# A change to a kernel

A Trainium2 kernel in raw Bass. Each change is traced through the code before it is run; then its result is given, and at the end why.

## The inputs

From the reference program:

~~~python
D_MODEL = 1024
BATCH = 1
SEQ = 256
DEPTH = 2
MIX_WIDTH = D_MODEL
A_HEADS = 8
A_HEAD_DIM = 64
IDX_HEADS = 8
IDX_DIM = 64
TOPK_MAX = 256
Q_BLOCK = 128
B_HEADS = 4
B_KEY_DIM = 64
B_VAL_DIM = 128
GATE_RANK = 16
GATE_TAU = 16.0
CHUNK = 64
D_FF = 2816
N_EXPERTS = 8
TOP_K_EXPERTS = 2
MOE_BLOCK = 256
N_DENSE = (DEPTH + 1) // 2
N_MOE = DEPTH // 2
DN_ALPHA = (2 * DEPTH) ** 0.25
DN_BETA = (8 * DEPTH) ** -0.25
NORM_EPS = 1e-5
A_Q_W = A_HEADS * A_HEAD_DIM
A_K_W = A_HEAD_DIM
A_V_W = A_HEAD_DIM
I_Q_W = IDX_HEADS * IDX_DIM
I_K_W = IDX_DIM
I_W_W = IDX_HEADS
B_Q_W = B_HEADS * B_KEY_DIM
B_K_W = B_HEADS * B_KEY_DIM
B_V_W = B_HEADS * B_VAL_DIM
B_G_W = B_HEADS * B_VAL_DIM
B_A_W = GATE_RANK
SEG_WIDTHS = (A_Q_W, A_K_W, A_V_W, I_Q_W, I_K_W, I_W_W, B_Q_W, B_K_W, B_V_W, B_G_W, B_A_W)
VALUE_SEGS = (2, 8)
PROJ_WIDTH = A_Q_W + A_K_W + A_V_W + I_Q_W + I_K_W + I_W_W + B_Q_W + B_K_W + B_V_W + B_G_W + B_A_W
kernel_name = 'hybrid_dsa_gla_deepnorm_moe'
def setup_inputs(seed: int = 0) -> dict:
    key = jax.random.key(seed)
    ks = jax.random.split(key, 20)
    f32 = jnp.float32
    nrm = lambda k, shape: jax.random.normal(k, shape, f32)
    col_scale = jnp.concatenate([
        jnp.full((w,), DN_BETA if i in VALUE_SEGS else 1.0, f32) for i, w in enumerate(SEG_WIDTHS)])
    return {
        'x': nrm(ks[0], (BATCH, SEQ, D_MODEL)),
        'c': nrm(ks[1], (BATCH, D_MODEL)),
        'w_in': nrm(ks[2], (DEPTH, D_MODEL, PROJ_WIDTH)) * (D_MODEL ** -0.5) * col_scale,
        'w_a2': nrm(ks[3], (DEPTH, GATE_RANK, B_HEADS * B_KEY_DIM)) * (GATE_RANK ** -0.5),
        'b_a': 0.1 * nrm(ks[4], (DEPTH, B_HEADS * B_KEY_DIM)),
        'gla_norm_g': 1.0 + 0.1 * nrm(ks[5], (DEPTH, B_VAL_DIM)),
        'w_out': nrm(ks[6], (DEPTH, MIX_WIDTH, D_MODEL)) * (MIX_WIDTH ** -0.5) * DN_BETA,
        'w_mod': nrm(ks[7], (DEPTH, D_MODEL, 6 * D_MODEL)) * (D_MODEL ** -0.5) * 0.1,
        'b_mod': 0.01 * nrm(ks[8], (DEPTH, 6 * D_MODEL)),
        'ln_g': 1.0 + 0.1 * nrm(ks[9], (DEPTH, 2, D_MODEL)),
        'ln_b': 0.02 * nrm(ks[10], (DEPTH, 2, D_MODEL)),
        'ffn_w_gate': nrm(ks[11], (N_DENSE, D_MODEL, D_FF)) * (D_MODEL ** -0.5),
        'ffn_w_up': nrm(ks[12], (N_DENSE, D_MODEL, D_FF)) * (D_MODEL ** -0.5),
        'ffn_w_down': nrm(ks[13], (N_DENSE, D_FF, D_MODEL)) * (D_FF ** -0.5) * DN_BETA,
        'w_router': nrm(ks[14], (N_MOE, D_MODEL, N_EXPERTS)) * (D_MODEL ** -0.5),
        'b_router': 0.01 * nrm(ks[15], (N_MOE, N_EXPERTS)),
        'moe_w_gate': nrm(ks[16], (N_MOE, N_EXPERTS, D_MODEL, D_FF)) * (D_MODEL ** -0.5),
        'moe_w_up': nrm(ks[17], (N_MOE, N_EXPERTS, D_MODEL, D_FF)) * (D_MODEL ** -0.5),
        'moe_w_down': nrm(ks[18], (N_MOE, N_EXPERTS, D_FF, D_MODEL)) * (D_FF ** -0.5) * DN_BETA,
    }
def setup_inputs(seed=0):
    import zlib
    import numpy as np
    out = dict(_drawn_inputs(seed))
    spreads = {}
    factors = {'b_a': 4.067, 'b_mod': 2.701, 'b_router': 21.744}
    for name, (base, spread) in spreads.items():
        noise = np.random.default_rng([zlib.crc32(name.encode()), seed]).standard_normal(out[name].shape)
        drawn = base * np.exp(spread * noise) if base else spread * noise
        out[name] = __import__('jax').numpy.asarray(drawn.astype(out[name].dtype))
    for name, factor in factors.items():
        out[name] = (out[name] * factor).astype(out[name].dtype)
    return out
~~~

## The kernel

This version passes the check below. Parts that the changes do not touch are left out, as marked.

~~~python
from contextlib import ExitStack
import concourse.bass as bass
from concourse import mybir
F32 = mybir.dt.float32
F32R = mybir.dt.float32r
I32 = mybir.dt.int32
ALU = mybir.AluOpType
ACT = mybir.ActivationFunctionType
AX = mybir.AxisListType
P = 128
D = 1024
KT = D // P
T = 256
TT = T // P
DEPTH = 2
# ... lines 16 to 23 left out
NE = 8
# ... lines 25 to 27 left out
WMAX = 1024
NRAW, NHIGH = 10, 5
GU_AT, DOWN_AT = (None, 0, 12, 24), (8, 20, 32)
PER_EXPERT, FIRST = 35, 8
PER_PAIR = 2 * PER_EXPERT
FREE = 4
LAST1, LAST2 = NE // 2 - 1, NE - 1
# ... lines 35 to 45 left out
W_IN_UNITS = [(IQ, 256), (IQ + 256, 256), (IK, 72), (AQ, 256), (AQ + 256, 256), (AK, 128), (BQ, 256),
              (BK, 256), (BA, RANK), (BV, 256), (BV + 256, 256), (BG, 256), (BG + 256, 256)]
NIN = len(W_IN_UNITS)
# ... lines 49 to 56 left out
def hybrid_decoder(nc, x, c, w_in, w_a2, b_a, gla_norm_g, w_out, w_mod, b_mod, ln_g, ln_b,
# ... lines 58 to 60 left out
    with ctx:
# ... lines 62 to 73 left out
        x_sb = place("x_sb", [P, TT, D])
# ... lines 75 to 77 left out
        hfull = place("hfull", [P, KT, T])
        ycat_at = top[0]
        ycat = place("ycat", [P, TT, D])
        rows_at = top[0]
        g_row = place("g_row", [P, D])
# ... lines 83 to 89 left out
        ones = place("ones", [P, T])
# ... lines 91 to 94 left out
        ident = place("ident", [P, P])
# ... lines 96 to 103 left out
        modT = place("modT", [P, DEPTH * 48])
# ... lines 105 to 120 left out
        wr = place("wr", [P, KT, NE])
        br_row = place("br_row", [P, NE])
# ... lines 123 to 178 left out
        npass_f = place("npass_f", [P, 4])
        npass_i = place("npass_i", [P, 2], I32)
# ... lines 181 to 184 left out
        mod_acc = [place(f"mod_acc{i}", [P, D]) for i in range(2)]
        assert top[0] <= 229344, top[0]
        mod_ring = [[place(f"mod_row{l}{i}", [P, D], at=(ycat_at if i >= 2 else hfull_at if l else hidT_at) + 4 * D * (i % 2))
# ... lines 188 to 191 left out
        raw_w = [place(f"raw_w{i}", [P, 2, WMAX], at=raw_at[i]) for i in range(NRAW)]
        low_w = [place(f"low_w{i}", [P, 2, WMAX], F32R, at=raw_at[i]) for i in range(NRAW)]
        one_P = place("one_P", [P, TT, 2, P], F32R, at=over + 40 * 1024)
        high_w = [place(f"high_w{i}", [P, 2, WMAX], F32R, at=high_at[i]) for i in range(NHIGH)]
        heT_H = place("heT_H", [P, KT, P], F32R, at=hidT_at)
        heT_L = place("heT_L", [P, KT, P], F32R, at=hidT_at + 4096)
        he = place("he", [P, WMAX], at=hidT_at + 8192)
        score, dsel, prob, relu = [score0, score1], [dsel0, dsel1], [prob0, prob1], [relu_a, relu_b]
        xH0 = place("xH0", [P, D], F32R, at=rows_at)
        xH1 = place("xH1", [P, D], F32R, at=rows_at + 4096)
# ... lines 202 to 207 stand in the diff
            return tokens[:, 4 * i:4 * i + 4, :].rearrange("p a b -> p (a b)").rearrange("p (k n) -> p k n", k=KT)
        xgH = [half(hT_H, i) for i in range(2)]
        xgL = [half(hT_L, i) for i in range(2)]
        gate3_row = mod_acc[1]
        bank = [ctx.enter_context(nc.psum_tensor(f"bank{i}", [P, 512], F32)) for i in range(8)]
        s = {}
        for name in """const x_ld stage_ld stage2_ld small_ld rows_ld wa2_ld pads stageT cols_rd cact mod_sum row_rd mod_ps modT x_ln xT_ps hfull hT_H hT_L
            gdiag g_ps g_row wH wL proj evac idx_ps relu idxacc dve_chain act_chain pool_chain z_ps az decay
# ... lines 216 to 222 stand in the diff
        row_ld = [sem(f"s_row_ld{i}") for i in range(4)]
        w_ld = [sem(f"s_w_ld{i}") for i in range(2)]
        f_ld = {k: [sem(f"s_f_ld_{k}{i}") for i in range(2)] for k in "gud"}
        m_ld = [sem(f"s_m_ld{i}") for i in range(NRAW)]
# ... lines 227 to 255 left out
        def _(sp):
            for k in range(KT):
                sp.dma_start(mod_first[:, k, :], w_mod[0, k * P:(k + 1) * P, 0:2 * D]).then_inc(mod_ld[k], 16)
                if k >= KT - TT:
                    t = k - (KT - TT)
                    sp.dma_start(x_sb[:, t, :], x[0, t * P:(t + 1) * P, :]).then_inc(s["x_ld"], 16)
            def load_mod_rows(rows):
                for n in rows:
# ... lines 264 to 268 left out
                    if n == ROWS_L0:
                        sp.wait_ge(s["hT_L"], 4)
                        sp.wait_ge(s["g_ps"], 4)
                        sp.wait_ge(s["x_ln"], 2)
# ... lines 273 to 308 left out
            def slot_free(pr, n):
                if not isinstance(pr, int) or pr or n >= NRAW - FIRST:
                    sp.wait_ge(s["m_used"], pr * PER_PAIR + FIRST + n - NRAW + 1 + FREE)
            def load_gate_up(e, pr, n, c):
                f = slice(CHUNK_AT[c], CHUNK_AT[c] + CHUNK_W[c])
                for k in range(KT):
# ... lines 315 to 317 left out
                    sp.dma_start(raw_w[i][:, 0, 0:CHUNK_W[c]], mg[e, rows, f]).then_inc(m_ld[i], 16)
                    sp.dma_start(raw_w[i][:, 1, 0:CHUNK_W[c]], mu[e, rows, f]).then_inc(m_ld[i], 16)
# ... lines 320 to 343 left out
            sp.wait_ge(s["npass"], 1)
            npass = sp.value_load(npass_i[0:1, 0:1], min_val=1, max_val=2)
            n_last = sp.value_load(npass_i[0:1, 1:2], min_val=LAST1, max_val=LAST2)
# ... lines 347 to 351 left out
            for t in range(TT):
                sp.wait_ge(s["x_ln"], 7 + t)
                sp.dma_start(out[0, t * P:(t + 1) * P, :], x_sb[:, t, :]).then_inc(s["stored"], 16)
            sp.wait_ge(s["stored"], 16 * TT)
        @block.gpsimd
        def _(pool):
            n = [0]
            def link(ins):
                n[0] += 1
                ins.then_inc(s["pool_chain"], 1)
                pool.wait_ge(s["pool_chain"], n[0])
# ... lines 363 to 366 left out
            pool.dma_start(wr[:], w_router[0].rearrange("(k p) e -> p k e", p=P)).then_inc(s["small_ld"], 16)
            pool.dma_start(br_row[:], b_router[0:1, :].broadcast_to([P, NE])).then_inc(s["small_ld"], 16)
# ... lines 369 to 389 left out
            def load_rows(ph):
                l, k = ph // 2, ph % 2
                pool.dma_start(lng_row[:], ln_g[l, k:k + 1, :].broadcast_to([P, D])).then_inc(s["rows_ld"], 16)
                pool.dma_start(lnb_row[:], ln_b[l, k:k + 1, :].broadcast_to([P, D])).then_inc(s["rows_ld"], 16)
# ... lines 394 to 400 left out
            for l in range(DEPTH):
                if l:
                    pool.wait_ge(s["x_ln"], 4 * l)
# ... lines 404 to 406 left out
                pool.dma_start(gnorm[:], gla_norm_g[l:l + 1, :].broadcast_to([P, B_DV])).then_inc(s["wa2_ld"], 16)
# ... lines 408 to 417 left out
                pool.wait_ge(s["x_ln"], 4 * l + 2)
# ... lines 419 to 421 left out
            pool.wait_ge(s["xsplitL"], 2)
            pool.memset(ycat[:], 0.0).then_inc(s["m_acc"], 4)
# ... lines 424 to 427 left out
        def _(act):
            A = nc.scalar.activation
            n = [0]
            def link(ins):
                n[0] += 1
                ins.then_inc(s["act_chain"], 1)
                act.wait_ge(s["act_chain"], n[0])
            act.wait_ge(s["cols_rd"], 1)
            A(c_act[:], cols[:, 96:104], ACT.Silu).then_inc(s["cact"], 1)
            def conv_unit(l, u):
# ... lines 438 to 443 left out
                if u in (U_IKW, U_AKV):
# ... lines 445 to 447 left out
                    A(dst[:, :, 128:128 + w], src[:, :, 64:64 + w], ACT.Copy).then_inc(s["wH"], 1)
                else:
                    w = unit_src(l, u)[1]
                    A(dst[:, :, 0:w], src[:, :, 0:w], ACT.Copy).then_inc(s["wH"], 1)
# ... lines 452 to 482 left out
            def high_of_tokens(ph):
                for h in range(2):
                    act.wait_ge(s["hfull"], ph * KT + 4 * h + 4)
                    A(hT_H[:, 4 * h:4 * h + 4, :], hfull[:, 4 * h:4 * h + 4, :], ACT.Copy).then_inc(s["hT_H"], 1)
            def gate_row(ph, base=4, row=g_row):
                for h in range(2):
                    act.wait_ge(s["g_ps"], 2 * ph + h + 1)
                    A(row[:, h * 512:h * 512 + 512], bank[base + h][:], ACT.Copy).then_inc(s["g_row"], 1)
# ... lines 491 to 495 left out
            def mixer(l):
# ... lines 497 to 528 left out
                A(at_sb[:, 2, :], bank[2][:], ACT.Copy).then_inc(s["at_sb"], 1)
# ... lines 530 to 536 left out
                for t in range(TT):
# ... lines 538 to 542 left out
                    for g in range(2) if t == 0 else range(2, NG):
                        act.wait_ge(s["pt_ps"], l * NG + g + 1)
                        dst = pT0[:, 4 * g:4 * g + 4, :] if t == 0 else pT1[:, 4 * (g - 2):4 * (g - 2) + 4, :]
                        A(dst, bank[1 + g % 2][:].rearrange("p (a b) -> p a b", a=4), ACT.Copy).then_inc(s["pt_sb"], 1)
                for b in range(4):
                    act.wait_ge(s["yT_ps"], 4 * l + b + 1)
                    A(hT_H[:, 2 * b:2 * b + 2, :], bank[b][:].rearrange("p (a t) -> p a t", a=2), ACT.Copy)\
                        .then_inc(s["yT_H"], 1)
                for u in range(NIN + 2, NU):
# ... lines 552 to 557 stand in the diff
                    act.wait_ge(s["proj"], NU)
                elif q == 1:
                    act.wait_ge(s["yT_L"], 4)
                else:
                    act.wait_ge(s["f_gu"], 2 * (q - 1))
                for i, (k, raw) in enumerate((("g", raw_g), ("u", raw_u))):
                    act.wait_ge(f_ld[k][q % 2], 16 * (q // 2 + 1))
                    A(gu_H[q % 2][:, :, i * FC:(i + 1) * FC], raw[q % 2][:], ACT.Copy).then_inc(s["f_guH"], 1)
# ... lines 566 to 569 left out
            for q in range(STEPS + 1):
# ... lines 571 to 577 left out
                if q >= 1:
                    act.wait_ge(f_ld["d"][(q - 1) % 2], 16 * ((q - 1) // 2 + 1))
                    for j in range(2):
                        if q >= 2:
                            act.wait_ge(s["f_d"], 4 * (q - 1))
                        A(d_H[:, j, :], raw_d[(q - 1) % 2][:, j, :], ACT.Copy).then_inc(s["f_dH"], 1)
# ... lines 584 to 586 left out
                    A(hidT_H[:, 1], bank[7][:, 0:256].rearrange("p (a t) -> p a t", a=2), ACT.Copy).then_inc(s["f_tH"], 1)
                if q < STEPS:
# ... lines 589 to 595 left out
                    A(hidT_H[:, 0], bank[4][:, 0:256].rearrange("p (a t) -> p a t", a=2), ACT.Copy).then_inc(s["f_tH"], 1)
            mixer(1)
            def high(pr, n, w=WMAX, ends=False):
                g = FIRST + n
                if not isinstance(pr, int) or pr or g >= NHIGH:
                    act.wait_ge(s["m_used"], pr * PER_PAIR + g - NHIGH + 1 + FREE)
                act.wait_ge(m_ld[g % NRAW], pr * landed(g, g + PER_PAIR - NRAW, False) + landed(g % NRAW, g, ends))
                A(high_w[g % NHIGH][:, :, 0:w], raw_w[g % NRAW][:, :, 0:w], ACT.Copy).then_inc(s["m_high"], 1)
            def silu_chunk(pr, par, cc):
                E, w = pr * 2 + par, CHUNK_W[cc % 3] // 2
                act.wait_ge(s["m_used"], pr * PER_PAIR + (FIRST + par * PER_EXPERT + GU_AT[cc] + KT if cc else KT) + FREE)
# ... lines 607 to 617 left out
            def gathered(done, r, first=6):
                act.wait_ge(s["xg_ps"], done + r + 1)
                for b, part in ((first, hT_H), (first + 1, hT_L)):
                    last = A(part[:].rearrange("p a b -> p (a b)").rearrange("p (i k n) -> p i k n", i=2, k=KT)[:, :, 2 * r:2 * r + 2, :],
                             bank[b][:].rearrange("p (k i n) -> p i k n", k=2, i=2), ACT.Copy)
                last.then_inc(s["xg"], 1)
            def expert_rows(E, pr, n):
                act.wait_ge(s["m_used"], pr * PER_PAIR + FIRST + n + FREE)
                for h in range(2):
                    A(yH[:, h * 512:h * 512 + 512], bank[4 + h][:], ACT.Copy).then_inc(s["m_yH"], 1)
            def slots_of_tokens(E):
                act.wait_ge(s["m_st"], E + 1)
                A(one_S[:], bank[7][:, 0:T], ACT.Copy).then_inc(s["m_S"], 1)
            act.wait_ge(s["proj"], 2 * NU)
            for k in range(2):
# ... lines 633 to 642 stand in the diff
                gathered(0, r, 6 if r % 2 == 0 else 4)
            for k in range(3, 8):
                high(0, k - FIRST)
            silu_chunk(0, 0, 0)
# ... lines 647 to 673 left out
            act.wait_ge(s["npass"], 1)
            n_last = act.value_load(npass_i[0:1, 1:2], min_val=LAST1, max_val=LAST2)
# ... lines 676 to 685 left out
        def _(pe):
            mm = nc.tensor.matmul
            def transposed_tokens(src, signal):
                for b in range(4):
                    for i in range(2):
                        for t in range(TT):
                            kt = 2 * b + i
# ... lines 693 to 695 left out
            def gate_row(ph, diag, base=4):
                pe.wait_ge(s["gdiag"], ph + 1)
                for h in range(2):
                    mm(bank[base + h][:], ones[:, 0:P], diag[:, h * 512:(h + 1) * 512], start=True, stop=True)\
                        .then_inc(s["g_ps"], 1)
            pe.wait_ge(s["const"], 1)
            pe.wait_ge(s["stage_ld"], 48)
            nc.tensor.transpose(bank[7][:, 0:P], stage[:], ident[:]).then_inc(s["stageT"], 1)
# ... lines 704 to 712 left out
            sum_chunk(ycat[:, 1, :], bank[6][:, KT:2 * KT]).then_inc(s["mod_ps"], 1)
            pe.wait_ge(s["stage2_ld"], 32)
            nc.tensor.transpose(bank[7][:, 0:P], stage2[:], ident[:]).then_inc(s["stageT"], 1)
            def project(l, u):
# ... lines 717 to 719 left out
                if u == 0:
                    pe.wait_ge(s["hT_L"], 4 * l + 2)
                    if l:
                        pe.wait_ge(s["modT"], 11)
                elif 4 <= u < NIN:
                    pe.wait_ge(s["evac"], l * NIN + u - 3)
                    if l == 0 and u == U_BA + 4:
                        pe.wait_ge(s["modT"], 3)
                elif u == NIN:
                    pe.wait_ge(s["yT_L"], 4 * (l + 1))
                elif u == NIN + 1 and l == 0:
                    pe.wait_ge(s["modT"], 5)
                b = bank[4 + (u % 4 if u < NIN else u - NIN)]
                base = (u % 2) * 256
                if l == 0 and u == U_BA:
                    for a in (2, 3):
                        pe.wait_ge(s["row_rd"], (a - 1) * KT)
                        sum_chunk(mod_acc[a % 2], b[:, T + a * KT:T + (a + 1) * KT]).then_inc(s["mod_ps"], 1)
# ... lines 738 to 766 left out
            def mixer(l):
# ... lines 768 to 770 left out
                for u in range(NIN):
                    project(l, u)
                    if u == U_AQ0:
                        pe.wait_ge(s["evac"], l * NIN + 3)
                        head_products(l, iqT, ikP, 0, "relu", "idx_ps")
                    if u == U_BV0:
                        pe.wait_ge(s["evac"], l * NIN + 9)
# ... lines 778 to 796 left out
                pe.wait_ge(s["evac"], NIN * (l + 1))
# ... lines 798 to 810 left out
                for t in range(TT):
# ... lines 812 to 825 left out
                    for h in range(A_HEADS):
# ... lines 827 to 829 left out
                        else:
                            mm(bank[7][:, e], pT1[:, 2 * h, :], av[:, 0, :], start=True, stop=False)
                            last = mm(bank[7][:, e], pT1[:, 2 * h + 1, :], av[:, 1, :], start=False, stop=True)
                    last.then_inc(s["pv_ps"], 1)
                if l == 0:
                    pe.wait_ge(s["lg_sb"], NG)
                    for a in (4, 5):
                        pe.wait_ge(s["row_rd"], (a - 1) * KT)
                        sum_chunk(mod_acc[a % 2], bank[5][:, a * KT:(a + 1) * KT]).then_inc(s["mod_ps"], 1)
                pe.wait_ge(s["ycat"], l + 1)
                transposed_tokens(ycat, "yT_ps")
                for u in range(NIN, NU):
# ... lines 842 to 847 stand in the diff
                return last
            def hidden_transposes(t, b):
                for j in range(2):
                    last = nc.tensor.transpose(b[:, j * P:(j + 1) * P], hid[:, t, j * P:(j + 1) * P], ident[:])
                return last
            def down(t, j, y, first, last_of_all):
                for h in range(2):
                    cc = slice(h * 512, (h + 1) * 512)
# ... lines 856 to 863 left out
            pe.wait_ge(s["g_row"], 4)
            ybank = [[bank[2], bank[3]], [bank[5], bank[6]]]
            for q in range(STEPS + 1):
# ... lines 867 to 885 left out
                if q < STEPS:
                    pe.wait_ge(s["f_hid"], 2 * q + 1)
                    if q in MOD_AT_STEP:
                        a = MOD_AT_STEP[q]
                        pe.wait_ge(s["row_rd"], ROWS_L0 + (a + 1) * KT)
                        pe.wait_ge(s["f_tL"], 2 * q)
                        sum_chunk(mod_acc[a % 2], bank[4][:, T:T + KT]).then_inc(s["mod_ps"], 1)
                    hidden_transposes(0, bank[4]).then_inc(s["f_t"], 1)
            pe.wait_ge(s["row_rd"], len(MOD_ROWS))
# ... lines 895 to 914 stand in the diff
            mm(bank[7][:, 24:32], ones[:, 0:P], sel[:, 0, :], start=True, stop=False)
            mm(bank[7][:, 24:32], upper[:], sel[:, 1, :], start=False, stop=True)
            mm(bank[7][:, 32:40], ones[:, 0:P], sel[:, 0, :], start=True, stop=False)
            mm(bank[7][:, 32:40], ones[:, 0:P], sel[:, 1, :], start=False, stop=True).then_inc(s["rank_ps"], 1)
            def gather(r, first=6):
                for i in range(2):
                    kt = 2 * r + i
                    for o, part in ((bank[first], xH), (bank[first + 1], xL)):
                        for t in range(TT):
                            last = mm(o[:, i * 256:(i + 1) * 256], part[t][:, kt * P:(kt + 1) * P],
                                      one_P[:, t].rearrange("p i n -> p (i n)"), start=(t == 0), stop=(t == TT - 1))
                last.then_inc(s["xg_ps"], 1)
            def scatter(i, b):
# ... lines 928 to 930 left out
                mm(bank[b][:], one_S[:, tok], yL[:, cc], start=False, stop=True).then_inc(s["m_sc"], 1)
            def gate_up_tile(pr, n, k, c, i):
                w = CHUNK_W[c] // 2
                H, L = high_w[(FIRST + n) % NHIGH], low_w[(FIRST + n) % NRAW]
                pe.wait_ge(s["m_low"], pr * PER_PAIR + FIRST + n + 1)
# ... lines 936 to 941 left out
            def down_pairs(E, pr, n, c, pairing):
                pe.wait_ge(s["m_tL"], E * 6 + 2 * c + 2)
                for a in range(TILES[c] // 2):
                    if pairing:
                        if a == 0:
                            pe.wait_ge(s["m_acc"], E * 4 + 8)
                            pe.wait_ge(s["G"], pr + 2)
                        else:
                            pe.wait_ge(s["xg"], pr * 4 + 4 + a)
                        gather(a)
                    H, L = high_w[(FIRST + n + a) % NHIGH], low_w[(FIRST + n + a) % NRAW]
                    pe.wait_ge(s["m_low"], pr * PER_PAIR + FIRST + n + a + 1)
# ... lines 954 to 959 left out
            def hidden_tiles(E, cc):
                pe.wait_ge(s["m_hid"], E * 6 + 2 * cc + 2)
                for j in range(TILES[cc % 3]):
                    rows = he[:, (j // 2) * 256:(j // 2 + 1) * 256].rearrange("s (p j) -> s j p", j=2)[:, j % 2, :]
                    last = nc.tensor.transpose(bank[6 + j // 4][:, (j % 4) * P:(j % 4 + 1) * P], rows, ident[:])
# ... lines 965 to 967 left out
            def slot_transposes(E):
                pe.wait_ge(s["m_oS"], E + 1)
                for t in range(TT):
                    last = nc.tensor.transpose(bank[7][:, t * P:(t + 1) * P], one_G[:, t, :].bitcast(F32), ident[:])
# ... lines 972 to 988 stand in the diff
                    if cc < 3 or not ends:
                        if cc == 3 and par:
                            pe.wait_ge(s["xg"], pr * 4 + 8)
# ... lines 992 to 1007 left out
                    if cc < 3:
                        pe.wait_ge(s["m_acc"], E * 4 + 2 * cc + 4)
                        if pairing:
                            pe.wait_ge(s["xg"], pr * 4 + 8)
# ... lines 1012 to 1026 left out
        def _(dve):
            V = nc.vector
            n = [0]
            def link(ins):
                n[0] += 1
                ins.then_inc(s["dve_chain"], 1)
                dve.wait_ge(s["dve_chain"], n[0])
# ... lines 1034 to 1056 left out
            last.then_inc(s["modT"], 1)
            dve.wait_ge(s["modT"], 1)
            def gate_diag(ph, diag):
                g = modT[:, 48 * (ph // 2) + 16 + 24 * (ph % 2):48 * (ph // 2) + 24 + 24 * (ph % 2)]
                V.tensor_tensor(diag.rearrange("p (k t) -> p k t", k=KT), ident[:].unsqueeze(1).broadcast_to([P, KT, P]),
                                g.unsqueeze(2).broadcast_to([P, KT, P]), ALU.mult).then_inc(s["gdiag"], 1)
            def modulate(ph):
                base = 48 * (ph // 2) + 24 * (ph % 2)
                for kt in range(KT):
# ... lines 1066 to 1069 left out
                    dve.wait_ge(s["xT_ps"], 4 * ph + kt // 2 + 1)
                    V.tensor_scalar(hfull[:, kt, :], bank[kt // 2][:, (kt % 2) * T:(kt % 2 + 1) * T], scale, shift,
                                    ALU.mult, ALU.add).then_inc(s["hfull"], 1)
# ... lines 1073 to 1099 left out
            def low_unit(l, u):
# ... lines 1101 to 1103 left out
                if u in (U_IKW, U_AKV):
# ... lines 1105 to 1107 left out
                    V.tensor_tensor(L[:, :, 128:128 + w], src[:, :, 64:64 + w], H[:, :, 128:128 + w].bitcast(F32),
                                    ALU.subtract).then_inc(s["wL"], 1)
# ... lines 1110 to 1113 left out
            def layer_norm(ph, terms):
                dve.wait_ge(s["g_row"], 2 * ph + 2)
# ... lines 1116 to 1118 left out
                for t in range(TT):
                    terms(t)
                    link(V.scalar_tensor_tensor(out=ycat[:, t, :], in0=x_sb[:, t, :], scalar=ALPHA, in1=ycat[:, t, :],
                                                op0=ALU.mult, op1=ALU.add))
                    for h in range(2):
                        last = V.bn_stats(stats[:, t, h, :], ycat[:, t, h * 512:(h + 1) * 512])
# ... lines 1125 to 1135 stand in the diff
            def indexer(l):
                for k, (t, heads, keys) in enumerate(HEAD_GROUPS):
                    dve.wait_ge(s["relu"], l * NG + k + 1)
                    for i, h in enumerate(heads):
# ... lines 1140 to 1142 left out
                        else:
                            last = V.scalar_tensor_tensor(out=score[t][:], in0=src, scalar=iw[:, t, h:h + 1],
                                                          in1=score[t][:], op0=ALU.mult, op1=ALU.add)
# ... lines 1146 to 1158 left out
            def decay(l):
# ... lines 1160 to 1173 left out
                V.tensor_tensor(dec0[:].rearrange("p a (j b) -> p (a j) b", b=BLK), blocks,
                                mid.broadcast_to([P, 2 * T // BLK, BLK]), ALU.subtract).then_inc(s["decay"], 1)
# ... lines 1176 to 1181 left out
            def decay_products(l):
                dve.wait_ge(s["evac"], l * NIN + U_BK + 1)
# ... lines 1184 to 1196 left out
            def mixer(l):
# ... lines 1198 to 1201 left out
                for u in range(NIN + 2):
# ... lines 1203 to 1211 left out
                    if l == 0 and u == U_BA + 2:
                        dve.wait_ge(s["evac"], U_BA + 1)
                        for a in (2, 3):
                            conditioning(0, a, bank[4 + U_BA % 4][:, T + a * KT:T + (a + 1) * KT]).then_inc(s["modT"], 1)
                    if u == U_AQ1:
                        dve.wait_ge(s["evac"], l * NIN + 3)
# ... lines 1218 to 1226 left out
                for tb in range(2):
                    dve.wait_ge(s["at_ps"], 3 * l + tb + 1)
                    V.tensor_tensor(at_sb[:, tb, :].rearrange("p (h t) -> p h t", h=4),
                                    bank[tb][:].rearrange("p (h t) -> p h t", h=4),
                                    upper_eq[:].unsqueeze(1).broadcast_to([P, 4, P]), ALU.mult).then_inc(s["at_msk"], 1)
                for k, (t, heads, keys) in enumerate(HEAD_GROUPS):
# ... lines 1233 to 1238 left out
                    if k in (1, NG - 1):
                        dve.wait_ge(s["lg_sb"], l * NG + k + 1)
                        V.tensor_reduce(nmax[:, t, :], prob[t][:], AX.X, ALU.max, negate=True).then_inc(s["nmax"], 1)
                dve.wait_ge(s["evac"], l * NIN + NIN)
# ... lines 1243 to 1260 left out
                last.then_inc(s["ycat"], 1)
                if l == 0:
                    dve.wait_ge(s["mod_ps"], 5)
                    for a in (4, 5):
                        conditioning(0, a, bank[5][:, a * KT:(a + 1) * KT]).then_inc(s["modT"], 1)
                for b in range(4):
                    dve.wait_ge(s["yT_H"], 4 * l + b + 1)
                    k = slice(2 * b, 2 * b + 2)
                    V.tensor_tensor(hT_L[:, k, :], bank[b][:].rearrange("p (a t) -> p a t", a=2),
                                    hT_H[:, k, :].bitcast(F32), ALU.subtract).then_inc(s["yT_L"], 1)
                dve.wait_ge(s["modT"], 5 if l == 0 else 11)
                gate_diag(ph, prob0[:].rearrange("p h t -> p (h t)"))
# ... lines 1273 to 1283 stand in the diff
                def terms(t):
                    for v in range(4):
                        if t == 0:
                            dve.wait_ge(s["proj"], l * NU + NIN + v + 1)
                        cc = slice(v * 256, (v + 1) * 256)
                        last = V.tensor_tensor(ycat[:, t, cc], bank[4 + v][:, t * 256:(t + 1) * 256], g_row[:, cc], ALU.mult)
# ... lines 1290 to 1299 left out
            for q in range(STEPS + 1):
# ... lines 1301 to 1310 left out
                if q >= 1:
# ... lines 1312 to 1316 left out
                    V.tensor_tensor(hidT_L[:, 1], bank[7][:, 0:256].rearrange("p (a t) -> p a t", a=2),
                                    hidT_H[:, 1].bitcast(F32), ALU.subtract).then_inc(s["f_tL"], 1)
                if q < STEPS:
# ... lines 1320 to 1325 left out
                    if q in MOD_AT_STEP:
                        conditioning(1, MOD_AT_STEP[q], bank[4][:, T:T + KT]).then_inc(s["modT"], 1)
                    V.tensor_tensor(hidT_L[:, 0], bank[4][:, 0:256].rearrange("p (a t) -> p a t", a=2),
                                    hidT_H[:, 0].bitcast(F32), ALU.subtract).then_inc(s["f_tL"], 1)
            def dense_terms(t):
                dve.wait_ge(s["f_d"], 4 * STEPS - (2 if t == 0 else 0))
                for h in range(2):
                    cc = slice(h * 512, (h + 1) * 512)
                    last = V.tensor_tensor(ycat[:, t, cc], bank[(2, 5)[t] + h][:], g_row[:, cc], ALU.mult)
                link(last)
            dve.wait_ge(s["mod_ps"], 11)
# ... lines 1337 to 1343 stand in the diff
            rank, sel, rank_m = rt[7], rt[8], rt[9]
# ... lines 1345 to 1352 stand in the diff
                link(V.tensor_tensor(cand[:], cand[:], rev, ALU.mult))
                link(V.tensor_reduce(v2[:, 5, :], cand[:], AX.X, ALU.max))
                link(V.tensor_tensor(mark[:], cand[:], wide(v2[:, 5, :]), ALU.is_equal))
            first_highest(lg, v2[:, 0, :], oh1)
            link(V.scalar_tensor_tensor(out=lg2[:], in0=oh1[:], scalar=FILL, in1=lg[:], op0=ALU.mult, op1=ALU.add))
# ... lines 1358 to 1374 stand in the diff
            link(V.tensor_tensor(rank_m[:], rank[:], sel[:], ALU.mult))
# ... lines 1376 to 1385 stand in the diff
                last.then_inc(s[signal], 1)
            def pair_one_hot(col):
                for t in range(TT):
                    for i in range(2):
# ... lines 1390 to 1399 stand in the diff
            link(V.tensor_tensor(v2[:, 1, :], v2[:, 3, :], v2[:, 0, :], ALU.mult))
            V.tensor_tensor(tmp[:], oh1[:], wide(v2[:, 0, :]), ALU.mult)
            link(V.tensor_tensor(gate[:], oh2[:], wide(v2[:, 1, :]), ALU.mult))
# ... lines 1403 to 1413 stand in the diff
                    dve.wait_ge(s["m_silu"], E * 6 + 2 * cc + h + 1)
                    a = he[:, h * w:(h + 1) * w]
                    V.tensor_tensor(a, a, bank[2 + h][:, 0:w], ALU.mult).then_inc(s["m_hid"], 1)
            def low_hidden(pr, par, cc):
                E, nt = pr * 2 + par, TILES[cc % 3]
                for h in range(2):
                    dve.wait_ge(s["m_tH"], E * 6 + 2 * cc + h + 1)
                    n = min(4, nt - 4 * h)
                    V.tensor_tensor(heT_L[:, 4 * h:4 * h + n, :], bank[6 + h][:, 0:n * P].rearrange("p (a t) -> p a t", a=n),
                                    heT_H[:, 4 * h:4 * h + n, :].bitcast(F32), ALU.subtract).then_inc(s["m_tL"], 1)
            def expert_rows(E):
                for h in range(2):
                    dve.wait_ge(s["m_yH"], E * 2 + (h + 1))
                    cc = slice(h * 512, (h + 1) * 512)
                    V.tensor_tensor(yL[:, cc], bank[4 + h][:], yH[:, cc].bitcast(F32), ALU.subtract).then_inc(s["m_yL"], 1)
            def accumulate(E, quarters, banks):
                for i, b in zip(quarters, banks):
                    t, h = i // 2, i % 2
                    a = ycat[:, t, h * 512:(h + 1) * 512]
                    dve.wait_ge(s["m_sc"], E * 4 + (i + 1))
                    if i == 0:
# ... lines 1435 to 1442 stand in the diff
            for k in range(3):
                low(0, k)
            low_hidden(0, 0, 0)
# ... lines 1446 to 1473 left out
            dve.wait_ge(s["npass"], 1)
            n_last = dve.value_load(npass_i[0:1, 1:2], min_val=LAST1, max_val=LAST2)
# ... lines 1476 to 1479 left out
            dve.wait_ge(s["xg"], n_done * 2)
# ... lines 1481 to 1510 left out
~~~

## The check

Each version is built for the chip and then run in the instruction-level simulator with its race detector on. The run must end, and the outputs must be finite and agree with the reference within bounds. A version can fail by a data race, a semaphore race, a deadlock, NaN or inf, wrong values, a read of memory that it has not written, or a refusal by the build. The simulator fills memory that was never written with NaN and refuses most reads of bytes that still belong to an earlier tile. The race detector takes semaphore waits and drains, with what follows from them, as order. Queue order serves between TensorE's matmuls and transposes, except in the row-tile case below; on another engine it does not order a compute instruction's write after an earlier compute instruction's read, whatever the distance. It also counts as data races, when nothing orders them, two engines on one PSUM bank and 32-partition quadrant, reads included; two matmuls from different row tiles of one tiling mode into one bank and quadrant; and two Pool instructions in which different Q7 cores both read or both write the same 16 partitions, the cores being counted from each operand's start partition. A wait on an engine's compute instruction covers its earlier compute instructions. Most reads of SBUF or PSUM bytes last written under another tensor's name are refused, padding included.

## Change 1, to the kernel above

~~~diff
--- before.py
+++ after.py
@@ -202,6 +202,7 @@
         xL0 = place("xL0", [P, D], F32R, at=rows_at + 8192)
         xL1 = place("xL1", [P, D], F32R, at=hfull_at + 4096)
         xH, xL = [xH0, xH1], [xL0, xL1]
+        XB, XB_ORDER = ((4, 5), (6, 3)), ((0, 0), (1, 0), (1, 1), (0, 1))
         yH = place("yH", [P, D], F32R, at=hfull_at)
         yL = place("yL", [P, D], F32R, at=spare_at)
         def half(tokens, i):
@@ -216,7 +217,7 @@
             qe ke kx_e kfac_rd gla_in at_ps at_sb at_msk o_ps ssq rms lg_ps lg_sb nmax pexp pt_ps pt_sb pv_ps ycat
             yT_ps yT_H yT_L mv rstd x_n ln_cols stored
             f_guH f_guL f_gu f_silu f_hid f_t f_tH f_tL f_dH f_dL f_d
-            rt_ps lg8 expd sel rank_ps npass rdiag r_ps xmod xsplit xsplitL G xg_ps xg
+            rt_ps lg8 expd sel rank_ps npass counts lg_rd xb_ps xsplit xsplitL G xg_ps xg
             m_high m_low m_used m_silu m_hid m_t m_tH m_tL m_oS m_st m_S m_sc m_acc m_yH m_yL m_end""".split():
             s[name] = sem("s_" + name)
         mod_ld = [sem(f"s_mod_ld{i}") for i in range(KT)]
@@ -552,6 +553,8 @@
                     conv_unit(l, u)
                     if u == NIN + 2:
                         gate_row(2 * l, 0)
+                    if l and u == NIN + 3:
+                        gate_row(3, 2, gate3_row)
             mixer(0)
             def dense_conv_gu(q):
                 if q == 0:
@@ -633,10 +636,11 @@
                 high(0, k - FIRST)
             normalise(2)
             high(0, 2 - FIRST)
-            gate_row(3, 1, gate3_row)
-            for t in range(TT):
-                act.wait_ge(s["xmod"], t + 1)
-                A(xH[t][:], ycat[:, t, :], ACT.Copy).then_inc(s["xsplit"], 1)
+            for i, (t, h) in enumerate(XB_ORDER):
+                act.wait_ge(s["xb_ps"], i + 1)
+                if t:
+                    act.wait_ge(s["x_ln"], 6)
+                A(xH[t][:, h * 512:(h + 1) * 512], bank[XB[t][h]][:], ACT.Copy).then_inc(s["xsplit"], 1)
             act.wait_ge(s["lg8"], 1)
             A(v2[:, 3, :], v2[:, 2, :], ACT.Exp).then_inc(s["expd"], 1)
             for r in range(4):
@@ -842,6 +846,8 @@
                     project(l, u)
                     if u == NIN:
                         gate_row(2 * l, prob0[:].rearrange("p h t -> p (h t)"), 0)
+                    if l and u == NIN + 1:
+                        gate_row(3, mod_acc[0], 2)
             def gate_up(b, sH, sL, buf):
                 for kt in range(KT):
                     last = mm3(b[:], sH(kt), sL(kt), gu_H[buf][:, kt, :], gu_L[buf][:, kt, :], kt == 0, kt == KT - 1)
@@ -895,20 +901,21 @@
             sum_chunk(mod_acc[1], bank[4][:, T:T + KT]).then_inc(s["mod_ps"], 1)
             mixer(1)
             pe.wait_ge(s["x_n"], 6)
+            pe.wait_ge(s["g_row"], 2 * DEPTH * 2)
             transposed_tokens(ycat, "xT_ps")
-            pe.wait_ge(s["rdiag"], 2)
-            for i, b in enumerate((4, 5, 6, 3)):
-                if i == 3:
-                    pe.wait_ge(s["hfull"], 4 * KT)
-                mm(bank[b][:], ones[:, 0:P], mod_ring[0][i // 2][:, (i % 2) * 512:(i % 2 + 1) * 512],
-                   start=True, stop=True).then_inc(s["r_ps"], 1)
             pe.wait_ge(s["small_ld"], 32)
-            for t in range(TT):
-                for kt in range(KT):
-                    last = mm(bank[7][:, t * NE:(t + 1) * NE], hfull[:, kt, t * P:(t + 1) * P], wr[:, kt, :],
+            for kt in range(KT):
+                pe.wait_ge(s["hfull"], 3 * KT + kt + 1)
+                for t in range(TT):
+                    last = mm(bank[(7, 5)[t]][:, 0:NE], hfull[:, kt, t * P:(t + 1) * P], wr[:, kt, :],
                               start=(kt == 0), stop=(kt == KT - 1))
             last.then_inc(s["rt_ps"], 1)
-            gate_row(3, mod_acc[0], 1)
+            for i, (t, h) in enumerate(XB_ORDER):
+                if i == 3:
+                    pe.wait_ge(s["lg_rd"], 1)
+                for k in range(4):
+                    last = nc.tensor.transpose(bank[XB[t][h]][:, k * P:(k + 1) * P], hfull[:, 4 * h + k, t * P:(t + 1) * P], ident[:])
+                last.then_inc(s["xb_ps"], 1)
             pe.wait_ge(s["sel"], 1)
             sel = rt[8]
             mm(bank[7][:, 16:24], upper[:], sel[:, 0, :], start=True, stop=True)
@@ -972,17 +979,17 @@
                 last.then_inc(s["m_st"], 1)
             pe.wait_ge(s["G"], 1)
             pe.wait_ge(s["xsplitL"], 2)
-            pe.wait_ge(s["g_row"], 2 * DEPTH * 2)
             for r in range(4):
                 if r >= 2:
                     pe.wait_ge(s["xg"], r - 1)
                 gather(r, 6 if r % 2 == 0 else 4)
-            n_last = pe.value_load(npass_i[0:1, 1:2], min_val=LAST1, max_val=LAST2)
             for k in range(KT):
                 if k % 2 == 0:
                     pe.wait_ge(s["xg"], k // 2 + 1)
                 gate_up_tile(0, k - FIRST, k, 0, 0)
             hidden_tiles(0, 0)
+            pe.wait_ge(s["npass"], 1)
+            n_last = pe.value_load(npass_i[0:1, 1:2], min_val=LAST1, max_val=LAST2)
             def pe_expert(pr, par, final, ends):
                 E = pr * 2 + par
                 for cc in (1, 2, 3):
@@ -1125,11 +1132,13 @@
                     link(last)
                     V.bn_aggr(mv[:, t, :], stats[:, t]).then_inc(s["mv"], 1)
                 if ph < 3:
+                    if ph == 2:
+                        norm_out(2, (0,))
                     modulate(ph + 1)
                     if ph < 2:
                         low_of_tokens(ph + 1)
-            def norm_out(ph):
-                for t in range(TT):
+            def norm_out(ph, ts=range(TT)):
+                for t in ts:
                     dve.wait_ge(s["x_n"], TT * ph + t + 1)
                     link(V.tensor_tensor(x_sb[:, t, :], ycat[:, t, :], lng_row[:], ALU.mult))
                     V.tensor_tensor(x_sb[:, t, :], x_sb[:, t, :], lnb_row[:], ALU.add).then_inc(s["x_ln"], 1)
@@ -1273,11 +1282,6 @@
                 if l == 0:
                     gate_diag(1, mod_acc[0][:])
                 else:
-                    for i, a in enumerate((4, 3)):
-                        V.tensor_tensor(mod_ring[0][i][:].rearrange("p (k t) -> p k t", k=KT),
-                                        ident[:].unsqueeze(1).broadcast_to([P, KT, P]),
-                                        modT[:, 48 + 8 * a:56 + 8 * a].unsqueeze(2).broadcast_to([P, KT, P]), ALU.mult)\
-                            .then_inc(s["rdiag"], 1)
                     gate_diag(3, mod_acc[0][:])
                 for u in range(NIN + 2, NU):
                     low_unit(l, u)
@@ -1337,7 +1341,7 @@
             conditioning(1, 5, bank[4][:, T:T + KT]).then_inc(s["modT"], 1)
             layer_norm(1, dense_terms)
             mixer(1)
-            norm_out(2)
+            norm_out(2, (1,))
             dve.wait_ge(s["rt_ps"], 1)
             dve.wait_ge(s["small_ld"], 32)
             lg, cand, oh1, lg2, oh2, tmp, gate = rt[0], rt[1], rt[2], rt[3], rt[4], rt[5], rt[6]
@@ -1345,8 +1349,10 @@
             def wide(v):
                 return v.unsqueeze(2).broadcast_to([P, TT, NE])
             rev = rev8[:].unsqueeze(1).broadcast_to([P, TT, NE])
-            link(V.tensor_tensor(lg[:], bank[7][:, 0:16].rearrange("p (t e) -> p t e", t=2),
-                                 br_row[:].unsqueeze(1).broadcast_to([P, TT, NE]), ALU.add))
+            for t in range(TT):
+                last = V.tensor_tensor(lg[:, t, :], bank[(7, 5)[t]][:, 0:NE], br_row[:], ALU.add)
+            last.then_inc(s["lg_rd"], 1)
+            dve.wait_ge(s["lg_rd"], 1)
             def first_highest(src, value, mark):
                 link(V.tensor_reduce(value, src[:], AX.X, ALU.max))
                 link(V.tensor_tensor(cand[:], src[:], wide(value), ALU.is_equal))
@@ -1358,17 +1364,17 @@
             first_highest(lg2, v2[:, 1, :], oh2)
             V.tensor_tensor(sel[:], oh1[:], oh2[:], ALU.add).then_inc(s["sel"], 1)
             V.tensor_tensor(v2[:, 2, :], v2[:, 1, :], v2[:, 0, :], ALU.subtract).then_inc(s["lg8"], 1)
-            dve.wait_ge(s["r_ps"], 4)
-            dve.wait_ge(s["x_ln"], 6)
-            for t in range(TT):
-                for i, b in enumerate((4, 5)):
-                    cc = slice(i * 512, (i + 1) * 512)
-                    last = V.tensor_tensor(ycat[:, t, cc], x_sb[:, t, cc], bank[b][:], ALU.mult)
-                link(last)
-                for i, b in enumerate((6, 3)):
-                    cc = slice(i * 512, (i + 1) * 512)
-                    last = V.tensor_tensor(ycat[:, t, cc], ycat[:, t, cc], bank[b][:], ALU.add)
-                last.then_inc(s["xmod"], 1)
+            def low(pr, n, w=WMAX):
+                g = FIRST + n
+                dve.wait_ge(s["m_high"], pr * PER_PAIR + g + 1)
+                V.tensor_tensor(low_w[g % NRAW][:, :, 0:w], raw_w[g % NRAW][:, :, 0:w], high_w[g % NHIGH][:, :, 0:w].bitcast(F32),
+                                ALU.subtract).then_inc(s["m_low"], 1)
+            def low_x(i):
+                t, h = XB_ORDER[i]
+                cc = slice(h * 512, (h + 1) * 512)
+                dve.wait_ge(s["xsplit"], i + 1)
+                return V.tensor_tensor(xL[t][:, cc], bank[XB[t][h]][:], xH[t][:, cc].bitcast(F32), ALU.subtract)
+            low_x(0)
             dve.wait_ge(s["sel"], 1)
             dve.wait_ge(s["rank_ps"], 1)
             link(V.tensor_scalar(rank[:], bank[7][:, 16:32].rearrange("p (t e) -> p t e", t=2), 1.0, None, ALU.add))
@@ -1376,10 +1382,7 @@
             link(V.memset(rank_tab[:], -1.0))
             V.tensor_scalar(rank_tab[:, :, 1:1 + NE], rank_m[:], -1.0, None, ALU.add)
             link(V.tensor_scalar(rank_tab[:, :, 1 + NE:1 + 2 * NE], rank_m[:], -1.0 - P, None, ALU.add))
-            link(V.tensor_reduce(npass_f[:, 0:1], bank[7][:, 32:40], AX.X, ALU.max))
-            link(V.tensor_scalar(npass_f[:, 1:2], npass_f[:, 0:1], float(P), 1.0, ALU.is_gt, ALU.add))
-            link(V.tensor_scalar(npass_f[:, 2:3], npass_f[:, 1:2], NE / 2.0, -1.0, ALU.mult, ALU.add))
-            V.tensor_copy(npass_i[:], npass_f[:, 1:3]).then_inc(s["npass"], 1)
+            V.tensor_reduce(npass_f[:, 0:1], bank[7][:, 32:40], AX.X, ALU.max).then_inc(s["counts"], 1)
             def one_hot(col, signal):
                 for t in range(TT):
                     last = V.tensor_scalar(one_G[:, t, :], slot_id[:], rank_tab[:, t, bass.ds(col, 1)], None, ALU.is_equal)
@@ -1390,10 +1393,15 @@
                         last = V.tensor_scalar(one_P[:, t, i, :], slot_id[:], rank_tab[:, t, bass.ds(col + i, 1)], None, ALU.is_equal)
                 last.then_inc(s["G"], 1)
             pair_one_hot(1)
-            for t in range(TT):
-                dve.wait_ge(s["xsplit"], t + 1)
-                last = V.tensor_tensor(xL[t][:], ycat[:, t, :], xH[t][:].bitcast(F32), ALU.subtract)
-                last.then_inc(s["xsplitL"], 1)
+            for i in range(1, 4):
+                last = low_x(i)
+            last.then_inc(s["xsplitL"], 2)
+            for k in range(3):
+                low(0, k - FIRST)
+            dve.wait_ge(s["counts"], 1)
+            link(V.tensor_scalar(npass_f[:, 1:2], npass_f[:, 0:1], float(P), 1.0, ALU.is_gt, ALU.add))
+            link(V.tensor_scalar(npass_f[:, 2:3], npass_f[:, 1:2], NE / 2.0, -1.0, ALU.mult, ALU.add))
+            V.tensor_copy(npass_i[:], npass_f[:, 1:3]).then_inc(s["npass"], 1)
             dve.wait_ge(s["expd"], 1)
             link(V.tensor_scalar(v2[:, 4, :], v2[:, 3, :], 1.0, None, ALU.add))
             link(V.reciprocal(v2[:, 0, :], v2[:, 4, :]))
@@ -1403,11 +1411,6 @@
             link(V.memset(gate_tab[:], 0.0))
             for p in range(2):
                 last = V.tensor_tensor(gate_tab[:, :, 1 + p * NE:1 + (p + 1) * NE], gate[:], tmp[:], ALU.add)
-            def low(pr, n, w=WMAX):
-                g = FIRST + n
-                dve.wait_ge(s["m_high"], pr * PER_PAIR + g + 1)
-                V.tensor_tensor(low_w[g % NRAW][:, :, 0:w], raw_w[g % NRAW][:, :, 0:w], high_w[g % NHIGH][:, :, 0:w].bitcast(F32),
-                                ALU.subtract).then_inc(s["m_low"], 1)
             def hidden_chunk(pr, par, cc):
                 E, w = pr * 2 + par, CHUNK_W[cc % 3] // 2
                 for h in range(2):
@@ -1435,8 +1438,6 @@
                         dve.wait_ge(s["m_acc"], E * 4 + 4)
                     V.scalar_tensor_tensor(out=a, in0=bank[b][:], scalar=gate_tab[:, t, bass.ds(E, 1)],
                                            in1=a, op0=ALU.mult, op1=ALU.add).then_inc(s["m_acc"], 1)
-            for k in range(3):
-                low(0, k - FIRST)
             for k in range(3, 8):
                 low(0, k - FIRST)
             hidden_chunk(0, 0, 0)
~~~

### Trace

**Step 1. Inventory, in diff order.**
- Names: `XB = ((4,5),(6,3))`, `XB_ORDER = ((0,0),(1,0),(1,1),(0,1))`. Semaphores `rdiag r_ps xmod` go; `counts lg_rd xb_ps` come.
- ACT mixer: `gate_row(3, 2, gate3_row)` at `u == NIN + 3`, l=1; banks 2, 3, buffer `mod_acc[1]`.
- ACT: `xH` filled in four halves from banks 4, 6, 3, 5 instead of from `ycat`.
- PE mixer: `gate_row(3, mod_acc[0], 2)` after unit NIN+1.
- PE: wait `g_row` 8 before the xT transposes; row matmuls removed; router kt-outer into banks 7 and 5; sixteen transposes of `hfull`.
- PE: `g_row` wait removed before the gathers; `value_load` moved behind `npass`.
- DVE: `norm_out` split, t=0 before `modulate(3)`, t=1 after the mixer.
- DVE: diagonals into `mod_ring[0]` removed; logits read from two banks; `low_x`; `npass` arithmetic and `low(0, -8..-6)` moved.

**Step 2. Early gate row, PE side.** Are banks 2 and 3 free at unit NIN+1? They last held yT blocks 2 and 3, and `project` at u == NIN waits `yT_L` 4*(l+1)=8, which follows ACT's `yT_H` reads. `gate_row(2)` uses banks 0 and 1. The diagonal needs `gdiag` 4: DVE issues `gate_diag(ph, prob0)` as the third and `gate_diag(3, mod_acc[0][:])` as the fourth, with nothing between them. Chunk (1,5) of `modT` was made before `layer_norm(1)`. No fault.

**Step 3. Early gate row, ACT side.** The waits are `g_ps` 7 and 8; PE has produced 2 per phase, so phase 3 gives exactly 7, 8. Can it block? ACT converts unit NIN+3 first, so PE's later units are not starved. PE reaches the row after unit NIN+1, whose weights ACT has already converted. `mod_acc[1]` was last read by PE's `sum_chunk(mod_acc[1], ...)` ahead of `mixer(1)`; `g_ps` 7 covers it. `g_row` becomes 5, 6, then 7, 8, and `layer_norm(2)` asks for 6. The order holds.

**Step 4. xT transposes over banks 0 to 3.** ACT's reads of banks 2 and 3 must be finished: `pe.wait_ge(s["g_row"], 2 * DEPTH * 2)` is 8, placed before `transposed_tokens`. Increment 8 comes from ACT before `normalise(2)`, so no cycle forms. This also does the duty of the wait removed before the gathers.

**Step 5. Split norm_out.** `norm_out(2, (0,))` waits `x_n` 5. ACT needs `mv` for that, and `mv` is incremented before this point. It overwrites `x_sb[:, 0]`, whose earlier reader is the linked `scalar_tensor_tensor`. `norm_out` is defined after `layer_norm` but before any call. `x_ln` moves to 5, then `norm_out(2, (1,))` waits `x_n` 6 and makes 6. Where DVE waits for `rows_ld` is left out; at the old call no wait stood between `mixer(1)` and `norm_out(2)`, so it lies inside omitted code, and whether it precedes the new call cannot be read. A wait in `layer_norm`'s omitted opening lines would cover it. A small residue remains.

**Step 6. Router.** Trip kt=0 waits `hfull` 25, kt=3 waits 28, kt=7 waits 32. Banks 7 and 5 were read by `terms` (`bank[4 + v]`), and DVE's hfull increments follow those reads. The groups interleave; would one `start` clear the other's bits? t=0 is in bank 7 and t=1 in bank 5, and the Trainium skill's PSUM page confines the clear to one bank. DVE reads banks 0 to 3 in `modulate` meanwhile; the banks are disjoint. `small_ld` 32 covers `wr`.

**Step 7. Logit read.** Two ops read `bank[7][:, 0:8]` and `bank[5][:, 0:8]` plus `br_row`, each with one PSUM input. The second increments `lg_rd`, and DVE waits for it; this covers the first too. PE's concurrent transposes go to banks 4, 6, 3. The fourth goes to bank 5 behind `lg_rd` 1. Could that stall? DVE reaches the read with `rt_ps` and `x_n` 6, both earlier. It is live.

**Step 8. Transpose values.** i=0: `hfull[:, 0..3, 0:128]` to bank 4, columns 0..511, giving token rows by features 0..511. i=2: `hfull[:, 4..7, 128:256]` to bank 3, features 512..1023 of t=1. ACT writes `xH[t][:, h*512:...]`, matching indices. `hfull` holds the normalised value times scale plus shift, which the router already consumes as the modulated x. Each transpose is fp32 into fp32. Bank 3's reader, `modulate` kt 6 and 7, is behind `hfull` 32.

**Step 9. xH over the rows.** xH0 lies at `rows_at`, that is `g_row`; its last reader is `terms` of phase 2, before `hfull`, before `xb_ps` 1. The t=0 half therefore needs no `x_ln`. xH1 lies 4 KiB up, on a norm row; `if t:` waits `x_ln` 6, after both norm_outs. xL0, at +8192, is written by DVE in `low_x(0)`. DVE queue order does not protect the earlier row read, but `dve.wait_ge(s["lg_rd"], 1)` covers `norm_out(2, (1,))`.

**Step 10. xL1 over hfull.** xL1 is bytes 4096..8191 of `hfull`, kt 4..7. `low_x(1)` writes kt 4, 5 after waiting only `xsplit` 2, while transposes i=2 and i=3 read exactly those tiles. Is that a race? Before the loop `for i in range(1, 4)` stands `dve.wait_ge(s["rank_ps"], 1)`; PE signals it after all sixteen transposes, and a wait covers earlier PE instructions. `low_x(0)`, issued before that wait, writes xL0, outside `hfull`. The overlap is safe, and router reads are earlier still. Both halves of xL1, xL0, xH0 and xH1 are written under those names before the gathers.

**Step 11. Banks after the split.** `low_x` reads its bank after `xsplit` i+1, so ACT has finished that bank. ACT at i=2 on bank 3 may overlap DVE's `low_x(0)` on bank 4; they are different. PE's rank matmuls use bank 7 only. Gathers write 6, 7, 4, 5 behind `G` and `xsplitL` 2. The single increment of 2 is on `low_x(3)`, covering the others and `xsplit` 4. The count reduce of `bank[7][:, 32:40]` precedes `G`.

**Step 12. ycat.** The memset waits `xsplitL` 2. DVE's norm reads are earlier, and PE's ycat reads ended before `xT_ps`, which DVE awaited. No reader is left exposed.

**Step 13. npass and low.** `low(0, k - 8)` for k=0,1,2 waits `m_high` 1, 2, 3, made by ACT before its XB loop. It overwrites raw bytes after ACT's read. `counts` 1 then orders the reduce before the arithmetic; two links, then `npass`. PE waits `npass` 1 before its `value_load`. PE's preceding `hidden_tiles(0, 0)` needs DVE's `hidden_chunk`, which comes after `npass`, so no loop. `low` is now defined before its first use and the old calls for k<3 are removed, so each counts once.

**Step 14. Removed work.** The diagonals at `hidT_at` had only the removed matmuls as readers. `xmod` gave ACT the `x_ln` 6 order, now explicit. Whether an omitted line names a removed semaphore cannot be seen.

**Step 15. Weighing.** No printed line gives a failure. The riskiest new access is `low_x(1)` writing xL1 over `hfull` kt 4 and 5, closed by the DVE wait on `rank_ps`. Next is `low_x(0)` over the norm row, closed by the `lg_rd` wait. The open residue is the unseen `rows_ld` wait for the earlier norm. The forecast is a pass.

Verdict before the run: it passes the check (chance of passing: 85 in 100).

### Result

The version passed the check. It also gave the right result on a Trainium2 chip.

## Why change 1 passed

A near version read memory that it had not written, or went out of bounds:

~~~text
RuntimeError: Attempt to read data for sbuf tensor npass_i_151 (id: 108) accessed memory that's uninitialized
~~~

From that version to this one:

~~~diff
--- before.py
+++ after.py
@@ -984,5 +984,4 @@
                     pe.wait_ge(s["xg"], r - 1)
                 gather(r, 6 if r % 2 == 0 else 4)
-            n_last = pe.value_load(npass_i[0:1, 1:2], min_val=LAST1, max_val=LAST2)
             for k in range(KT):
                 if k % 2 == 0:
@@ -990,4 +989,6 @@
                 gate_up_tile(0, k - FIRST, k, 0, 0)
             hidden_tiles(0, 0)
+            pe.wait_ge(s["npass"], 1)
+            n_last = pe.value_load(npass_i[0:1, 1:2], min_val=LAST1, max_val=LAST2)
             def pe_expert(pr, par, final, ends):
                 E = pr * 2 + par
~~~

The easiest place to break is PE's register load from `npass_i`. Before the change DVE wrote `npass_i` ahead of `pair_one_hot(1)`, so PE's `pe.wait_ge(s["G"], 1)` covered that write and the bare `value_load` was safe.

The change moves `V.tensor_copy(npass_i[:], npass_f[:, 1:3])` behind the one-hots, behind `last.then_inc(s["xsplitL"], 2)` and behind three `low` calls. Neither `G` 1 nor `xsplitL` 2 now says anything about `npass_i`. The new line `pe.wait_ge(s["npass"], 1)`, directly before the load, orders it after that write; at its new place behind `hidden_tiles(0, 0)` the load also follows PE's waits on DVE work issued after `npass`.

The near version lacks it and loads after the gathers. Its message names `npass_i` as uninitialized: a load that got there before DVE's copy. The message names no engine; PE's load is the one the differing lines move.

The new wait cannot block for ever. `hidden_tiles(0, 0)` before it needs `hidden_chunk(0, 0, 0)`, which DVE issues after `npass`, and DVE's work up to `npass` needs nothing from PE later than the rank matmuls.

The rule comes from the code and the check's terms: a semaphore wait does not cover what its producer did after that increment. The near version on a chip: not run.

The trace in hindsight. Step 13 decided it: it orders `counts`, the arithmetic, `npass` and PE's load, and shows there is no loop with `hidden_tiles(0, 0)`. It does not say that `G` used to cover this write, and Step 15 ranks `low_x(1)` over `hfull` as the riskiest access. That one is also real and is rightly closed by `rank_ps`.

Step 5 left the `rows_ld` wait open and Step 14 left open an omitted use of a removed semaphore; both lines are unprinted, and the pass settles both for the simulator. Step 9's "on a norm row" rests on left-out placements, as does Step 3's claim that the weights of unit NIN+1 were already converted.

To carry over. When a producer's compute write is moved behind a semaphore increment that a consumer on another engine relied on, list every reader of that buffer and check that each now waits for an increment carried by the write itself or by a later compute instruction or drain of its engine, register loads such as `value_load` included.
